# A change to a kernel

A Trainium2 kernel in raw Bass. Each change is traced through the code before it is run; then its result is given, and at the end why.

## The inputs

From the reference program:

~~~python
D_MODEL = 1024
BATCH = 1
SEQ = 1024
DEPTH = 1
CHUNK = 64
GDN_DK = 128
GDN_DV = 128
GDN_HEADS = D_MODEL // GDN_DV
GDN_QK_W = GDN_HEADS * GDN_DK
GDN_V_W = GDN_HEADS * GDN_DV
GDN_CONV = 4
GDN_CONV_W = 2 * GDN_QK_W + GDN_V_W
L2_EPS = 1e-6
RMS_EPS = 1e-6
SWA_HEAD_DIM = 64
SWA_Q_HEADS = D_MODEL // SWA_HEAD_DIM
SWA_KV_HEADS = 2
SWA_GROUP = SWA_Q_HEADS // SWA_KV_HEADS
SWA_Q_W = SWA_Q_HEADS * SWA_HEAD_DIM
SWA_KV_W = SWA_KV_HEADS * SWA_HEAD_DIM
WINDOW = 128
WIN_CHUNKS = WINDOW // CHUNK
N_BUCKETS = 32
MAX_DISTANCE = 128
PROJ_SIZES = (GDN_CONV_W, GDN_V_W, GDN_HEADS, GDN_HEADS, SWA_Q_W, SWA_KV_W, SWA_KV_W, D_MODEL, D_MODEL)
PROJ_WIDTH = sum(PROJ_SIZES)
N_GROUPS = 4
EXPERTS_PER_GROUP = 8
N_EXPERTS = N_GROUPS * EXPERTS_PER_GROUP
TOP_K = 2
EXPERT_FF = D_MODEL // 2
EXPERT_BLOCK = 256
LN_EPS = 1e-5
DEEPNORM_ALPHA = (2 * DEPTH) ** 0.25
DEEPNORM_BETA = (8 * DEPTH) ** -0.25
kernel_name = 'hybrid_gdn_swa_sink_hmoe_deepnorm_block'
~~~

The reference program's inputs, by name, type and shape:

~~~text
x: float32 [1, 1024, 1024]
c: float32 [1, 1024]
ln_in_g: float32 [1024]
ln_in_b: float32 [1024]
rel_bias: float32 [32, 16]
w_ada: float32 [1, 1024, 6144]
b_ada: float32 [1, 6144]
w_in: float32 [1, 1024, 7440]
conv_w: float32 [1, 4, 3072]
a_log: float32 [1, 8]
dt_bias: float32 [1, 8]
gdn_norm_w: float32 [1, 128]
sinks: float32 [1, 16]
w_out: float32 [1, 1024, 1024]
ln1_g: float32 [1, 1024]
ln1_b: float32 [1, 1024]
w_group: float32 [1, 1024, 4]
b_group: float32 [1, 4]
w_router: float32 [1, 1024, 32]
b_router: float32 [1, 32]
w_gate: float32 [1, 32, 1024, 512]
w_up: float32 [1, 32, 1024, 512]
w_down: float32 [1, 32, 512, 1024]
ln2_g: float32 [1, 1024]
ln2_b: float32 [1, 1024]
~~~

## The kernel

This version passes the check below. Parts that the changes do not touch are left out, as marked.

~~~python
from contextlib import ExitStack
import numpy as np
import concourse.bass as bass
from concourse import mybir
F32 = mybir.dt.float32
F16 = mybir.dt.float16
U32 = mybir.dt.uint32
I32 = mybir.dt.int32
ALU = mybir.AluOpType
ACT = mybir.ActivationFunctionType
X = mybir.AxisListType.X
P = 128
D = 1024
T = 1024
KC = D // P
TC = T // P
CHUNK = 64
H = 8
QH = 16
DH = 64
KEYS = 3 * CHUNK
# ... lines 22 to 27 left out
NB = 2 * T // P + E
# ... lines 29 to 32 left out
W_SCALE = 64.0
# ... lines 34 to 38 left out
for _name, _w in (("ident", P), ("ones", P), ("cum", P), ("chunk_ones", P), ("half", 2 * P), ("ident_chunk", CHUNK), ("mask_t", CHUNK),
# ... lines 40 to 57 left out
def constants():
# ... lines 59 to 68 left out
    put("half", np.concatenate([(i < CHUNK) * np.ones((1, P)), (i >= CHUNK) * np.ones((1, P))], 1))
# ... lines 70 to 78 left out
    put("token", n // 2 * P + n % 2 * T + i + 1.0)
# ... lines 80 to 91 left out
    def settle(self):
        self.eng.wait_ge(self.sem, self.base + self.n)
# ... lines 94 to 130 left out
def split_dense_high(nc, m, act, i, quarter=None):
    n = WIDE if i == 0 else 2 * P
    ks, done = (slice(0, KC), 4) if quarter is None else (slice(2 * quarter, 2 * quarter + 2), 1)
    act.wait_ge(m.w_in[i % 2], (i // 2 + 1) * 16 + (16 if i % 2 == 0 else 0))
    nc.scalar.activation(m.w16[:, i % 2, 0, ks, 0:n], m.w_ring[:, i % 2, ks, 0:n], ACT.Identity, scale=W_SCALE).then_inc(m.w_hi, done)
def split_dense_low(nc, m, dve, i, quarter=None):
    n = WIDE if i == 0 else 2 * P
    ks, done = (slice(0, KC), 4) if quarter is None else (slice(2 * quarter, 2 * quarter + 2), 1)
    dve.wait_ge(m.w_hi, 4 * i + (4 if quarter is None else quarter + 1))
    nc.vector.scalar_tensor_tensor(m.w16[:, i % 2, 1, ks, 0:n], m.w_ring[:, i % 2, ks, 0:n], W_SCALE, m.w16[:, i % 2, 0, ks, 0:n],
                                   ALU.mult, ALU.subtract).then_inc(m.w_lo, done)
# ... lines 142 to 145 left out
def split_gates_high(nc, m, act, n, js=slice(0, 3)):
    act.wait_ge(m.gate_in[n % 2], (n // 2 + 1) * 48)
    nc.scalar.activation(m.gate16[n % 2][:, js, 0], m.gate_ring[n % 2][:, js], ACT.Identity, scale=W_SCALE).then_inc(m.gate_hi, js.stop - js.start)
def split_gates_low(nc, m, dve, n, js=slice(0, 3)):
# ... lines 150 to 152 left out
def gate_products(nc, m, pe, n, j, first, end):
    for i in range(first, end):
        half, t = i // (3 * KC), i % (3 * KC)
        k, (wp, up) = t // 3, PASSES[t % 3]
        last = pe.matmul(m.ps[:, 2 * j + half, :], m.gate16[n % 2][:, j, wp, k, :], m.u[:, up, k, half * 512:half * 512 + 512],
# ... lines 158 to 160 left out
def prepare(nc, m, a):
# ... lines 162 to 164 left out
    with ExitStack() as ctx:
# ... lines 166 to 172 left out
        shift = m.sb("ln_minus_mean_rstd", [P, TC], ctx=ctx)
        stats = m.sb("ln_stats", [P, TC, 2, 6], ctx=ctx)
        std = m.sb("ln_std", [P, TC], ctx=ctx)
        eps = m.sb("ln_eps", [P, 1], ctx=ctx)
        sig_c = m.sb("sigmoid_c", [P, KC], ctx=ctx)
        one_sc = m.sb("one_plus_scale", [P, KC], ctx=ctx)
        u32 = m.sb("u_float32", [P, 4, 512], ctx=ctx)
        rel = m.sb("rel_bias", [BUCKETS, QH], ctx=ctx)
        rel_rows = m.sb("bias_by_distance", [QH, 320], ctx=ctx)
        mv, rstd = m.ln_mv, m.ln_rstd
        table_in, rest_in, vecs_in, small_in, x_in = m.sem("table_in"), m.sem("table_rest_in"), m.sem("vecs_in"), m.sem("small_in"), [m.sem(f"x_in{c}") for c in range(4)]
        wada_in = [m.sem(f"w_ada_in{n}") for n in range(len(GROUPED))]
        vecs_t, vecs_ok, sig_ok, silu_ok, ada_mm, part_ok, cols_mm = (m.sem(n) for n in (
            "vecs_transposed", "vecs_ready", "sig_c_ready", "silu_c_ready", "ada_summed", "ada_partial_ready", "ada_columns"))
        row_ok = [m.sem(f"ada_row_ready{n}") for n in range(2)]
        shift_ok = m.sem("ln_shift_ready")
        var_ok, std_ok, z_ok, ada_ok, zt = m.sem("var_ready"), m.sem("std_ready"), m.sem("z_ready"), m.sem("ada_ready"), m.sem("z_transposed")
        u32_even, u32_odd, hi_ok, ut_ok = m.sem("u_float32_even"), m.sem("u_float32_odd"), m.sem("u_high_ready"), m.sem("ut_ready")
        rel_in, bias_mm, bias_rows = m.sem("rel_bias_in"), m.sem("bias_rows_summed"), m.sem("bias_rows_copied")
        dve_p = m.sem("dve_steps_prepare")
        ps = m.ps
        w_view = a["w_ada"][0].rearrange("(k p) n -> p k n", p=P)
        x_view = a["x"][0].rearrange("(c p) d -> p c d", p=P)
        block = ctx.enter_context(nc.Block())
        @block.sync
        def _(sp):
# ... lines 199 to 209 stand in the diff
            load_dense(m, a, sp, 1)
            sp.wait_ge(bias_rows, 1)
            sp.dma_start(m.bias_dram.rearrange("i h x -> h i x"), rel_rows[:].rearrange("h (o x) -> h o x", o=1).to_broadcast([QH, COPIES, 320])
                         ).then_inc(m.bias_out, 16)
            sp.wait_ge(small_in, 16)
            sp.wait_ge(m.bias_out, 16)
        @block.tensor
        def _(pe):
# ... lines 218 to 223 left out
                pe.wait_ge(wada_in[k // 2 if k < 6 else k - 3], 16)
                for n in range(ON_TENSOR):
                    last = pe.matmul(ps[0:1, ROW[n], :], m.silu_c[:, k:k + 1], wada[:, k, n * 512:(n + 1) * 512], start=(k == 0), stop=(k == KC - 1))
                    if k == KC - 1:
                        last.then_inc(ada_mm, 1)
            def columns(n):
                pe.wait_ge(row_ok[n], 1)
                for j in range(4 * n, 4 * n + 4):
# ... lines 232 to 245 stand in the diff
                for t, (wp, up) in enumerate(PASSES):
                    last = pe.matmul(ps[:, half, :], m.w16[:, 0, wp, k, 0:P], m.u[:, up, k, half * 512:half * 512 + 512],
                                     start=(k == 0 and t == 0), stop=(k == KC - 1 and t == 2))
                if k == KC - 1:
                    last.then_inc(m.k_mm, 1)
# ... lines 251 to 267 stand in the diff
                if n == 8:
                    pe.wait_ge(rel_in, 16)
                    pe.wait_ge(rest_in, 16)
                    pe.matmul(ps[0:QH, 7, 0:320], rel[:], m.const("one_hot", BUCKETS), start=True, stop=True).then_inc(bias_mm, 1)
            for n in range(2 * KC - 4, 2 * KC):
                keys(n)
        @block.scalar
# ... lines 275 to 302 stand in the diff
            step(nc.vector.memset(eps[:], LN_EPS))
            dve.wait_ge(vecs_t, 1)
# ... lines 305 to 322 stand in the diff
                if k == 0:
                    last = nc.vector.tensor_scalar(part[:], piece, m.silu_c[:, 0:1], None, ALU.mult)
                else:
                    step.settle()
                    last = nc.vector.scalar_tensor_tensor(part[:], piece, m.silu_c[:, k:k + 1], part[:], ALU.mult, ALU.add)
                if k < KC - 1:
                    step(last)
            last.then_inc(part_ok, 1)
            dve.wait_ge(ada_mm, 2)
            nc.vector.tensor_copy(ada_row[:, 512:D], ps[0:1, ROW[1], :]).then_inc(row_ok[1], 1)
            dve.wait_ge(cols_mm, 1 + ON_TENSOR)
            step(nc.vector.tensor_tensor(ada[:], ps[:, 6, 0:2 * KC], m.vecs[:, 8:8 + 2 * KC], ALU.add))
            step.settle()
            step(nc.vector.tensor_scalar(one_sc[:], ada[:, KC:2 * KC], 1.0, None, ALU.add))
            step.settle()
            step(nc.vector.tensor_tensor(m.mod[:, 0, :], one_sc[:], m.vec("ln_in_g"), ALU.mult))
            step(nc.vector.tensor_tensor(m.mod[:, 1, :], one_sc[:], m.vec("ln_in_b"), ALU.mult))
# ... lines 340 to 359 stand in the diff
def attention(nc, m, a):
    QUADS = QH // 4
    STEPS = QUADS * TC
    DENSE = 3 * TC
    PER_UNIT = 14
    ENDS = {(3 * KC * (j + 1) - 1) // PER_UNIT: j for j in range(4)}
    SPLIT_AT = {first + q: (i, q) for i, first in ((3, 1), (4, TC), (5, 2 * TC), (6, 3 * TC)) for q in range(4)}
    with ExitStack() as ctx:
        w16 = m.w16
        qt = m.sb("q_transposed", [P, KC, T], ctx=ctx)
        kt = m.sb("k_transposed", [P, 2, CHUNK + T], ctx=ctx)
        vtok = m.sb("v_tokens", [P, TC + 1, P], ctx=ctx)
        bias = m.sb("bias", [P, QH, KEYS], ctx=ctx)
# ... lines 373 to 384 left out
        ps, sinks = m.ps, m.small[:, 16:32]
        place = lambda t: (t // TC, t % TC)
        side_rows = [slice(0, DH), slice(DH, P)]
        block = ctx.enter_context(nc.Block())
        @block.sync
        def _(sp):
            sp.wait_ge(m.bias_out, 16)
            for i in range(P // COPIES):
                sp.dma_start(bias[i * COPIES:(i + 1) * COPIES], bass.AP(tensor=m.bias_dram.tensor, offset=127 - i * COPIES,
# ... lines 394 to 398 left out
        def _(pe):
            def q_unit(n, first, end):
                j, half = n // 2, n % 2
# ... lines 402 to 409 left out
                for t in range(first, end):
                    k, (wp, up) = t // 3, PASSES[t % 3]
                    last = pe.matmul(ps[:, bank, :], w16[:, i % 2, wp, k, (j % 2) * P:(j % 2 + 1) * P],
                                     m.u[:, up, k, half * 512:half * 512 + 512], start=(t == 0), stop=(t == 3 * KC - 1))
# ... lines 414 to 440 left out
            def turn(t):
                pe.wait_ge(p_ok, t + 1)
                if t >= 1:
                    pe.wait_ge(pt_ok, t)
                for h in range(4):
                    for s in range(2):
                        at = (h % 2) * 2 * P + s * P
                        last = pe.transpose(ps[:, 4 + h // 2, at:at + P], pr[:, t % 2, h, s * P:(s + 1) * P], m.const("ident"))
                last.then_inc(p_t, 1)
# ... lines 450 to 472 left out
            for t in range(STEPS + 2):
# ... lines 474 to 478 left out
                if 1 <= t <= STEPS:
                    turn(t - 1)
                dense(t, 1)
        @block.scalar
        def _(act):
# ... lines 484 to 489 left out
            def keys(half):
                to = slice(CHUNK + half * 512, CHUNK + half * 512 + 512)
                act.wait_ge(k_mm, half + 1)
                nc.scalar.activation(kt[:, 0, to], ps[:, half, :], ACT.Identity, scale=1.0 / W_SCALE)
                for side in range(2):
                    last = nc.scalar.activation(kt[side_rows[side], 1, to], ps[side_rows[1 - side], half, :], ACT.Identity, scale=1.0 / W_SCALE)
                last.then_inc(k_ok, 1)
            def query(n):
                j, half = n // 2, n % 2
                bank = 4 + n if n < 4 else 2 + n % 2
                act.wait_ge(q_mm, n + 1)
                nc.scalar.activation(qt[:, j, half * 512:half * 512 + 512], ps[:, bank, :], ACT.Identity,
                                     scale=DH ** -0.5 / W_SCALE).then_inc(q_ok, 1)
            def exponentials(t):
                act.wait_ge(max_ok, t + 1)
                for h in range(4):
                    nc.scalar.activation(sp_[:, t % 2, h, :], sp_[:, t % 2, h, :], ACT.Exp, bias=neg_max[:, t % 2, h:h + 1],
                                         accum_out=sums[:, t % 2, h:h + 1])
                nc.scalar.activation(sink_exp[:, t % 2, :], sink_arg[:, t % 2, :], ACT.Exp).then_inc(exps, 1)
            def turn(t):
                act.wait_ge(p_t, t + 1)
                if t >= 2:
                    act.wait_ge(y_mm, t - 1)
                for pair in range(2):
                    last = nc.scalar.activation(pt[:, t % 2, 2 * pair:2 * pair + 2], ps[:, 4 + pair, :].rearrange("p (h s q) -> p h s q", h=2, s=2),
                                                ACT.Identity)
                last.then_inc(pt_ok, 1)
# ... lines 517 to 522 left out
            for t in range(STEPS + 1):
                if t < STEPS:
                    exponentials(t)
                if t >= 1:
                    turn(t - 1)
# ... lines 528 to 532 left out
        def _(dve):
            step = Steps(dve, dve_p)
            def mask(t):
# ... lines 536 to 542 left out
                for h in range(4):
                    at = (h // 2) * KEYS
                    last = nc.vector.tensor_tensor_reduce(out=sp_[:, t % 2, h, first:], in0=ps[:, h % 2, at + first:at + KEYS],
                                                          in1=bias[:, 4 * qd + h, first:], scale=1.0, scalar=-BIG, op0=ALU.add, op1=ALU.max,
# ... lines 547 to 552 left out
            def normalise(t):
# ... lines 554 to 557 left out
                step(nc.vector.reciprocal(r, r))
# ... lines 559 to 574 left out
            for c in range(TC):
                if c == 4:
                    split_dense_low(nc, m, dve, 1)
# ... lines 578 to 580 left out
            split_dense_low(nc, m, dve, 2)
            dve.wait_ge(bias_in, P // COPIES * 16)
            step(nc.vector.tensor_tensor(bias[:], bias[:], m.const("window").rearrange("p (o j) -> p o j", o=1).to_broadcast([P, QH, KEYS]), ALU.add))
            step.settle()
            for t in range(STEPS + 2):
# ... lines 586 to 591 left out
                if t in SPLIT_AT:
                    split_dense_low(nc, m, dve, *SPLIT_AT[t])
def project(nc, m, a):
# ... lines 595 to 600 left out
    with ExitStack() as ctx:
# ... lines 602 to 606 left out
        ssq = m.sb("k_square_sums", [1, T], ctx=ctx)
# ... lines 608 to 612 left out
        spare = m.early_work[:, 2 * (4 + T):]
# ... lines 614 to 618 left out
        eps = m.sb("norm_eps", [P, 1], ctx=ctx)
        tab, egl = m.tab, m.egl
        G, GC, NBETA, EKD, BG, BETA = range(6)
        ssq_in, ssq_t, root_ok, xa, beta_ok, ea_ok, y_ok, g_ok, sums_mm, exp_ok, tab_ok, gc_t, gc_row_ok, gc_out, eps_ok, late_out = (m.sem("scalars_" + n) for n in (
            "square_sums_in", "square_sums_turned", "roots", "softplus_arguments", "beta", "exp_a", "softplus_exps", "decays", "decay_sums", "exps",
            "decays_summed", "decays_turned", "decay_rows", "decay_rows_stored", "eps", "last_pieces_stored"))
        rows_in, z_in, z_ok, z_out = m.sem("ln_in_rows_in"), [m.sem("z_in0"), m.sem("z_in1")], m.sem("residual_ready"), [m.sem("residual_stored0"), m.sem("residual_stored1")]
        z_view = a["x"][0].rearrange("(c p) d -> p c d", p=P)
        res_view = m.res_dram.rearrange("(c p) d -> p c d", p=P)
        mm, copied, tap_ok, conv_ok, silu_ok, sq_ok, ssq_mm, ssq_ok, zeroed, dve_p = (m.sem(n) for n in (
# ... lines 629 to 631 left out
        m.conv_ok, m.silu_ok, m.late_out = conv_ok, silu_ok, late_out
        stored = [[m.sem(f"qkv_stored{side}{b}") for b in range(2)] for side in range(2)]
        ada_out, ssq_out, yb_out = [m.sem("ada_late_stored0"), m.sem("ada_late_stored1")], [m.sem("square_sums_stored0"), m.sem("square_sums_stored1")], m.sem("attention_stored")
        ps = m.ps
# ... lines 636 to 642 left out
        def _(sp):
# ... lines 644 to 681 left out
            for b in range(2):
                sp.wait_ge(silu_ok, 2 * POOLED + b + 1)
# ... lines 684 to 693 left out
            for half, rows_of in enumerate((slice(0, CHUNK), slice(CHUNK, P))):
# ... lines 695 to 702 left out
        def _(pe):
            def products(p):
                pe.wait_ge(m.w_lo, 4 * (FIRST + p + 1))
                for b in range(2):
                    if p >= 1:
                        pe.wait_ge(copied, p * 2 + b - 1)
                    for half in range(2):
                        for n in range(3 * KC):
                            k, (i, j) = n // 3, PASSES[n % 3]
                            last = pe.matmul(ps[:, 2 * b + half, :], w16[:, (FIRST + p) % 2, i, k, b * P:(b + 1) * P],
                                             m.u[:, j, k, half * 512:half * 512 + 512], start=(n == 0), stop=(n == 3 * KC - 1))
                    last.then_inc(mm, 1)
            def extras(p):
                if p in KEYED:
# ... lines 717 to 719 left out
                    for b in range(2):
                        for half in range(2):
                            last = pe.matmul(ps[0:1, 4 + 2 * b + half, :], m.const("ones")[:, 0:1], sq[:, b, half * 512:half * 512 + 512],
# ... lines 723 to 735 left out
                if p == 8:
                    pe.wait_ge(g_ok, 1)
                    for n, lhs in enumerate((m.const("cum"), m.const("chunk_ones"), m.const("half")[:, 0:P], m.const("half")[:, P:])):
# ... lines 739 to 752 left out
        def _(act):
# ... lines 754 to 757 left out
            def copy_out(p):
                for b in range(2):
# ... lines 760 to 762 left out
                    nc.scalar.activation(raw[:, b, 4:].rearrange("p (h t) -> p h t", h=2), ps[:, 2 * b:2 * b + 2, :],
                                         ACT.Identity, scale=1.0 / W_SCALE).then_inc(copied, 1)
                    act.wait_ge(copied, p * 2 + b + 1)
                    if p >= 1:
                        act.wait_ge(silu_ok, p * 2 + b - 1)
                    n = p * 2 + b
                    nc.scalar.activation(acc[:, b, :], raw[:, b, 4:4 + T], ACT.Identity, scale=conv[:, 3, n:n + 1]).then_inc(tap_ok, 1)
            def silus(p):
                for b in range(2):
# ... lines 772 to 774 left out
                    nc.scalar.activation(silu[:, p % 2, b, :], acc[:, b, :], ACT.Silu).then_inc(silu_ok, 1)
                if p in KEYED:
                    act.wait_ge(silu_ok, p * 2 + 2)
# ... lines 778 to 782 left out
            def sums(p):
                n = p - KEYED[0]
                act.wait_ge(ssq_mm, n + 1)
                for b in range(2):
                    if 2 * n + b >= 1:
                        act.wait_ge(ssq_out[1 - b], (n + b) * 16)
                    nc.scalar.activation(ssq[:].rearrange("p (h t) -> p h t", h=2), ps[0:1, 4 + 2 * b:6 + 2 * b, :], ACT.Identity
                                         ).then_inc(ssq_ok, 1)
            for p in range(PAIRS):
# ... lines 792 to 796 left out
                if p == 10:
                    act.wait_ge(gc_t, 1)
                    nc.scalar.activation(gc_rows[:, 1, :], ps[0:TC * H, 5, 0:P], ACT.Exp)
                    nc.scalar.activation(gc_rows[:, 0, :], ps[0:TC * H, 5, 0:P], ACT.Identity).then_inc(gc_row_ok, 1)
# ... lines 801 to 808 left out
                if p == 6:
                    act.wait_ge(xa, 2)
                    nc.scalar.activation(sc[:, 2], sc[:, 1], ACT.Exp, scale=-1.0).then_inc(y_ok, 1)
                if p == 10:
                    act.wait_ge(ssq_t, 1)
                    act.wait_ge(eps_ok, 1)
                    nc.scalar.activation(inv[:, 0], ps[:, 6, 0:TC * H].rearrange("p (h c) -> p c h", h=H), ACT.Sqrt, bias=eps[:, 0:1]).then_inc(root_ok, 1)
        @block.vector
        def _(dve):
            step = Steps(dve, dve_p)
            nc.vector.memset(raw[:, :, 0:4], 0.0).then_inc(zeroed, 1)
            def split_low(p):
                split_dense_low(nc, m, dve, FIRST + p)
            def convolve(p):
                for b in range(2):
                    n = p * 2 + b
                    dve.wait_ge(tap_ok, n + 1)
                    for t in range(3):
                        last = nc.vector.scalar_tensor_tensor(acc[:, b, :], raw[:, b, 1 + t:1 + t + T], conv[:, t, n:n + 1],
# ... lines 828 to 849 left out
            def log_decays():
# ... lines 851 to 853 left out
                step(nc.vector.reciprocal(sc[:, 3], sc[:, 3]))
# ... lines 855 to 880 left out
            def key_scalars():
                dve.wait_ge(root_ok, 1)
                step(nc.vector.reciprocal(inv[:, 0], inv[:, 0]))
# ... lines 884 to 896 left out
            def residual(c):
# ... lines 898 to 901 left out
                for h in range(2):
# ... lines 903 to 907 left out
                    nc.vector.tensor_tensor(z[:, h, :], z[:, h, :], rows[:, 1, h * 512:h * 512 + 512], ALU.add).then_inc(z_ok, 1)
            for p in range(PAIRS):
# ... lines 910 to 923 left out
                if p == 5:
                    nc.vector.memset(eps[:], NORM_EPS).then_inc(eps_ok, 1)
# ... lines 926 to 931 left out
        def _(pool):
            for p in range(POOLED):
                if 2 <= p < 2 + TC:
                    for h in range(2):
                        pool.wait_ge(z_ok, 2 * (p - 2) + h + 1)
# ... lines 937 to 946 left out
                for b in range(2):
                    n = p * 2 + b
                    pool.wait_ge(silu_ok, n + 1)
# ... lines 950 to 957 left out
def delta_rule(nc, m, a):
    with ExitStack() as ctx:
# ... lines 960 to 976 left out
        S = lambda name: sems[name]
# ... lines 978 to 984 left out
        ps = m.ps
        rows = [slice(0, CHUNK), slice(CHUNK, P)]
        ps4 = lambda b: ps[:, b, :].rearrange("p (h t) -> p h t", h=4)
        ps8 = lambda b: ps[:, b, :].rearrange("p (h t) -> p h t", h=H)
        part4 = lambda b, half: ps[:, b, half * 256:half * 256 + 256].rearrange("p (h t) -> p h t", h=4)
        heads = lambda g: slice(4 * g, 4 * g + 4)
        at8 = lambda h: slice(h * CHUNK, (h + 1) * CHUNK)
        at4 = lambda h, half=0: slice(half * 256 + (h % 4) * CHUNK, half * 256 + (h % 4 + 1) * CHUNK)
        wide4 = lambda h: slice((h % 4) * P, (h % 4 + 1) * P)
        qkv = m.qkv_dram.rearrange("n p t -> p n t")
        gc_view = m.gc_dram.rearrange("(c h) x t -> c h x t", c=TC)
        col = lambda c, j, hs=slice(0, H): tab[:, c, j, hs].rearrange("p (h o) -> p h o", o=1)
# ... lines 997 to 1001 left out
        def _(sp):
# ... lines 1003 to 1019 left out
            for b in range(2):
                sp.wait_ge(m.silu_ok, 2 * LAST_PAIR + b + 1)
# ... lines 1022 to 1032 left out
        def _(pe):
# ... lines 1034 to 1058 left out
            def turn(c):
                pe.wait_ge(S("t0_ok"), c + 1)
                if c >= 1:
                    pe.wait_ge(S("n_ok"), c * 10)
                for g in range(2):
                    for h in range(4 * g, 4 * g + 4):
                        for r in rows:
                            last = pe.matmul(ps[r, g, at4(h)], t_[r, h, :], m.const("ident_chunk")[r, :], start=True, stop=True)
                    last.then_inc(S("tt_mm"), 1)
# ... lines 1068 to 1135 left out
            for c in range(TC):
# ... lines 1137 to 1139 left out
                turn(c)
# ... lines 1141 to 1170 left out
        def _(act):
# ... lines 1172 to 1175 left out
            def solutions(c):
                act.wait_ge(S("u_mm"), c + 1)
                for g in range(2):
                    last = nc.scalar.activation(u[:, heads(g), :], ps4(4 + g), ACT.Identity)
                last.then_inc(S("u_ok"), 1)
                act.wait_ge(S("w_mm"), c + 1)
                for s in range(2):
                    last = nc.scalar.activation(wq[:, s, :, rows[s]], ps8(6 + s), ACT.Identity)
                last.then_inc(S("w_ok"), 1)
            def turn(c):
                for g in range(2):
                    act.wait_ge(S("tt_mm"), c * 2 + g + 1)
                    nc.scalar.activation(tt[:, heads(g), :], part4(g, 0), ACT.Identity).then_inc(S("tt0_ok"), 1)
            def level(c, k):
                for g in range(2):
                    act.wait_ge(S("n_mm"), c * 10 + 2 * (k - 1) + g + 1)
                    nc.scalar.activation(nsb[:, heads(g), :], part4(g, 0), ACT.Identity).then_inc(S("n_ok"), 1)
            def token_rows(c):
                for n, (dst, b, signal) in enumerate(((vt, 4, "v_ok"), (kt, 6, "k_ok"))):
# ... lines 1195 to 1197 left out
                    for g in range(2):
                        last = nc.scalar.activation(dst[:, heads(g), :], ps4(b + g), ACT.Identity)
                    last.then_inc(S(signal), 1)
            def output_rows(c, s):
                r = rows[1 - s]
                act.wait_ge(S("o_mm"), c * 2 + s + 1)
                nc.scalar.activation(orow[r].rearrange("p (b h) t -> p b (h t)", b=2), ps[r, 4 + 2 * s:6 + 2 * s, :], ACT.Identity
                                     ).then_inc(S("o_row_ok"), 1)
            def output(c):
                act.wait_ge(S("o_t"), c + 1)
                turned = ps[:, 6:8, :].rearrange("p b (h t) -> p (b h) t", h=4)
                for s in range(2):
                    last = nc.scalar.activation(m.o[:, :, c * P + s * CHUNK:c * P + (s + 1) * CHUNK], turned[:, :, rows[1 - s]], ACT.Identity)
                last.then_inc(S("o_ok"), 1)
            def last_rows(b):
                act.wait_ge(m.conv_ok, 2 * LAST_PAIR + b + 1)
                nc.scalar.activation(last_silu[:, b, :], acc[:, b, :], ACT.Silu).then_inc(m.silu_ok, 1)
            decays(0)
            for c in range(TC):
                if c >= 1:
                    solutions(c - 1)
                turn(c)
                for k in range(1, 5):
# ... lines 1221 to 1223 left out
                    if c == LAST - 1 and k < 4:
                        split_gates_high(nc, m, act, 0, slice(k - 1, k))
# ... lines 1226 to 1238 left out
        def _(dve):
# ... lines 1240 to 1299 left out
            def convolve_last(b, t):
                n = 2 * LAST_PAIR + b
                last = nc.vector.scalar_tensor_tensor(acc[:, b, :], raw[:, b, 1 + t:1 + t + T], conv[:, t, n:n + 1],
# ... lines 1303 to 1310 left out
            for c in range(TC):
# ... lines 1312 to 1318 left out
                if c == LAST - 1:
                    split_gates_low(nc, m, dve, 0, slice(0, 1))
# ... lines 1321 to 1327 left out
                if c == LAST - 1:
                    split_gates_low(nc, m, dve, 0, slice(1, 2))
# ... lines 1330 to 1334 left out
                if c == LAST - 1:
                    split_gates_low(nc, m, dve, 0, slice(2, 3))
# ... lines 1337 to 1370 left out
def merge(nc, m, a):
    LAST = H - 1
    with ExitStack() as ctx:
        m.gate_ring.append(m.sb("w_gates_ring1", [P, 3, KC, P], ctx=ctx))
        m.gate16.append(m.sb("w_gates_split1", [P, 3, 2, KC, P], F16, ctx=ctx))
        tiles = m.sb("attention_and_query_head", [P, 2, T], ctx=ctx)
        yb, qh = tiles[:, 0, :], tiles[:, 1, :]
        sq = m.sb("o_squares", [P, T], ctx=ctx)
        rms = m.sb("o_rms", [P, T], ctx=ctx)
        sig = m.sb("gate_sigmoids", [P, 3, T], ctx=ctx)
        part = m.sb("merged_part", [P, T], ctx=ctx)
# ... lines 1382 to 1388 left out
        stats = m.sb("ln1_stats", [P, 2, 6], ctx=ctx)
        mv = m.sb("ln1_mean_var", [P, 2], ctx=ctx)
        std = m.sb("ln1_std", [P, 1], ctx=ctx)
        rstd = m.sb("ln1_rstd", [P, 1], ctx=ctx)
# ... lines 1393 to 1399 left out
        squared, sq_ok, rms_mm, rms_ok, unit_ok, sig_ok, used, merged_ok, dve_p, eps_ok = (m.sem("merge_" + n) for n in (
            "squared", "squares", "rms_summed", "rms_ready", "unit_ready", "sigmoids", "gates_used", "ready", "dve_steps", "eps"))
        out_in, out_hi, out_lo = [m.sem(f"w_out_in{q}") for q in range(3)], m.sem("w_out_high_ready"), m.sem("w_out_low_ready")
        wr_in, y_mm, y_used, var_ok, std_ok, z1_ok, zt_mm, u2_ok, log_mm, log_ok, rows_in, z_free, u_ok, us_hi, us_lo = (m.sem("mix_" + n) for n in (
            "w_router_in", "summed", "used", "var_ready", "std_ready", "z1_ready", "u2_turned", "u2_turned_copied", "logits_summed", "logits_ready",
            "rows_in", "z_used", "u2_ready", "u2_high_ready", "u2_low_ready"))
        ps = m.ps
# ... lines 1407 to 1413 left out
        def out_ks(q):
            return slice(3 * q, min(3 * q + 3, KC))
# ... lines 1416 to 1460 left out
        def _(pe):
            def norms(n):
# ... lines 1463 to 1465 left out
                for half in range(2):
                    last = pe.matmul(ps[:, 6 + half, :], m.const("ones"), sq[:, half * 512:half * 512 + 512], start=True, stop=True)
# ... lines 1468 to 1477 left out
            def product(c, ks):
                if c >= 2:
                    pe.wait_ge(y_used, c - 1)
                for half in range(2):
                    for k in ks:
                        for wp, op in PASSES:
                            last = pe.matmul(ps[:, y_bank(c) + half, :], merged(k, op)[:, c * P:(c + 1) * P],
                                             m.w_out[:, wp, k, half * 512:half * 512 + 512], start=(k == 0 and wp == 0 and op == 0),
# ... lines 1486 to 1488 left out
            def turn(c):
                pe.wait_ge(u_ok, c + 1)
                if c >= 1:
                    pe.wait_ge(u2_ok, c)
                for k in range(KC):
                    last = pe.transpose(ps[:, 4 + k // 4, (k % 4) * P:(k % 4 + 1) * P], un[:, c % 2, k * P:(k + 1) * P], m.const("ident"))
                last.then_inc(zt_mm, 1)
# ... lines 1496 to 1509 left out
            for c in range(TC):
                if c < TC - 1:
                    product(c + 1, range(KC))
                turn(c)
# ... lines 1514 to 1517 left out
        def _(act):
            act.wait_ge(eps_ok, 1)
            def squares(n):
# ... lines 1521 to 1524 left out
                nc.scalar.activation(qh, qh, ACT.Square, scale=NORM_EPS ** 0.5 * P).then_inc(squared, 1)
            def roots(n):
                act.wait_ge(rms_mm, n + 1)
                if n >= 1:
                    act.wait_ge(unit_ok, n)
                nc.scalar.activation(halves(rms[:]), ps2(6), ACT.Sqrt, scale=1.0 / P, bias=rms_eps[:, 0:1]).then_inc(rms_ok, 1)
# ... lines 1531 to 1534 left out
            def sigmoids(n):
                for j in range(3):
                    if j == (2 if n == 0 else 1):
                        roots(n)
# ... lines 1539 to 1541 left out
                    nc.scalar.activation(halves(sig[:, j, :]), ps2(2 * j), ACT.Sigmoid, scale=1.0 / W_SCALE).then_inc(sig_ok, 1)
            def split_out_high(q):
                act.wait_ge(out_in[q], 16)
                nc.scalar.activation(m.w_out[:, 0, out_ks(q), :], out_piece(q), ACT.Identity, scale=W_SCALE).then_inc(out_hi, 1)
# ... lines 1546 to 1557 left out
            for c in range(TC):
                act.wait_ge(var_ok, c + 1)
                nc.scalar.activation(std[:], mv[:, 1:2], ACT.Sqrt, bias=ln_eps[:, 0:1]).then_inc(std_ok, 1)
# ... lines 1561 to 1563 left out
                nc.scalar.activation(us[:, c % 2, 0, :], un[:, c % 2, :], ACT.Identity).then_inc(us_hi, 1)
# ... lines 1565 to 1567 left out
                nc.scalar.activation(u2[:, c % 2].rearrange("p (h k) t -> p h (k t)", h=2), ps[:, 4:6, :], ACT.Identity).then_inc(u2_ok, 1)
        @block.vector
        def _(dve):
# ... lines 1571 to 1581 left out
            def gated(n):
                dve.wait_ge(rms_ok, n + 1)
                dve.wait_ge(sq_ok, n + 1)
                step(nc.vector.reciprocal(rms[:], rms[:]))
# ... lines 1586 to 1634 left out
            for c in range(TC):
# ... lines 1636 to 1643 left out
                for s in range(2):
                    step(nc.vector.bn_stats(stats[:, s, :], part[:, s * 512:(s + 1) * 512]))
                step.settle()
                nc.vector.bn_aggr(mv[:], stats[:]).then_inc(var_ok, 1)
                dve.wait_ge(std_ok, c + 1)
                step(nc.vector.reciprocal(rstd[:], std[:]))
                step.settle()
                nc.vector.tensor_scalar(m.z1[:, c, :], part[:], mv[:, 0:1], rstd[:, 0:1], ALU.subtract, ALU.mult).then_inc(z1_ok, 1)
# ... lines 1652 to 1666 left out
def route(nc, m, a):
    with ExitStack() as ctx:
# ... lines 1669 to 1694 left out
        ps = m.ps
# ... lines 1696 to 1728 left out
        def _(pool):
# ... lines 1730 to 1734 left out
            for s in range(2):
                pool.indirect_dma_start(m.xg[:, s].rearrange("p h d -> p (h d)"), None, m.u2_dram.rearrange("t h d -> t (h d)"),
                                        bass.IndirectOffsetOnAxis(ap=m.idx[:, s:s + 1], axis=0), bounds_check=T - 1, oob_is_err=False
                                        ).then_inc(m.x_in[s], 16)
# ... lines 1739 to 1830 left out
PIECES = tuple(kind + q for kind in KINDS for q in "01")
# ... lines 1832 to 1839 left out
def experts(nc, m, a, out):
    RING = 4
    HALF = KC // 2
    with ExitStack() as ctx:
        w16 = m.sb("w_gate_up_split", [P, 2, 2, KC, FF], F16, ctx=ctx)
        wd16 = m.sb("w_down_split", [P, 2, FF // P, D], F16, ctx=ctx)
        idx, xg, x_in = m.idx, m.xg, m.x_in
# ... lines 1847 to 1853 left out
        hi_ok, lo_ok, used = ({n: m.sem(f"moe_{n}_{what}") for n in PIECES} for what in ("high", "low", "used"))
        names = ("idx_ready row_ready x_turned x_hi x_lo silu hidden_summed hidden_hi hidden_ready hidden_turned hidden_copied y_ready").split()
        sems = {n: m.sem(f"moe_{n}") for n in names}
        S = lambda n: sems[n]
        y_stored = [m.sem("moe_y_stored0"), m.sem("moe_y_stored1")]
        sp_turns, pool_turns = m.sem("moe_sp_turns"), m.sem("moe_pool_turns")
        ps = m.ps
# ... lines 1861 to 1871 left out
        std = m.sb("ln2_std", [P, TC], ctx=ctx)
        rstd = m.sb("ln2_rstd", [P, TC], ctx=ctx)
        shift = m.sb("ln2_minus_mean_rstd", [P, TC], ctx=ctx)
        eps = m.sb("ln2_eps", [P, 1], ctx=ctx)
        mean_ok, std_ok, shift_ok, unit_ok, scaled_ok, added, sum_used, dve_p, act_p = (m.sem("combine_" + n) for n in (
# ... lines 1877 to 1939 left out
        def _(pool):
            def gather(i, s):
# ... lines 1942 to 1948 left out
                pool.indirect_dma_start(xg[:, s].rearrange("p h d -> p (h d)"), None, m.u2_dram.rearrange("t h d -> t (h d)"),
                                        bass.IndirectOffsetOnAxis(ap=idx[:, s:s + 1], axis=0), bounds_check=T - 1, oob_is_err=False
                                        ).then_inc(x_in[s], 16)
            def store(i, s):
# ... lines 1953 to 1961 left out
                pool.indirect_dma_start(m.y_dram, bass.IndirectOffsetOnAxis(ap=row[:, s:s + 1], axis=0), y[:, s, :], None,
                                        bounds_check=2 * T - 1, oob_is_err=False).then_inc(y_stored[s], 16)
# ... lines 1964 to 1977 left out
        def _(pe):
            def turn_x(i, s):
                n = i * 2 + s
                pe.wait_ge(x_in[s], (i + 1) * 16)
# ... lines 1982 to 2050 left out
        def _(act):
            def split_high(kind, i, s):
# ... lines 2053 to 2055 left out
                for q in "01":
# ... lines 2057 to 2059 left out
                    nc.scalar.activation(split(kind, 0, int(q)), staged(m, kind, int(q)), ACT.Identity, scale=W_SCALE).then_inc(hi_ok[kind + q], 1)
            def copy_x(i, s):
# ... lines 2062 to 2067 left out
                nc.scalar.activation(xt[:, s, 0].rearrange("p k t -> p (k t)"), half16(0), ACT.Identity).then_inc(S("x_hi"), 1)
# ... lines 2069 to 2077 left out
            def silu(i, s):
# ... lines 2079 to 2084 left out
                nc.scalar.activation(sg[:, s, :], ps[:, GU[s], :], ACT.Silu, scale=1.0 / W_SCALE).then_inc(S("silu"), 1)
            def hidden_high(i, s):
# ... lines 2087 to 2092 left out
                nc.scalar.activation(h16[:, s, 0, :], hid[:, s, :], ACT.Identity).then_inc(S("hidden_hi"), 1)
            def copy_hidden(i, s):
# ... lines 2095 to 2100 left out
                nc.scalar.activation(ht[:, s].rearrange("p h k t -> p (h k t)"), half16(GU[s]), ACT.Identity).then_inc(S("hidden_copied"), 1)
# ... lines 2102 to 2126 left out
            def moments(c):
                act.wait_ge(mean_ok, c + 1)
                nc.scalar.activation(square[:, c % 2, :], m.z1[:, c, :], ACT.Square, bias=mean[:, c:c + 1], accum_out=tot[:, 1, c:c + 1]).then_inc(act_p, 1)
                act.wait_ge(act_p, c + 1)
                nc.scalar.activation(std[:, c:c + 1], tot[:, 1, c:c + 1], ACT.Sqrt, scale=1.0 / D, bias=eps[:, 0:1]).then_inc(std_ok, 1)
            def unit(c):
                act.wait_ge(shift_ok, c + 1)
# ... lines 2134 to 2143 left out
        def _(dve):
            def split_low(kind, i, s, parts="01"):
                if not exists(i, s):
                    return
                for q in parts:
                    dve.wait_ge(hi_ok[kind + q], i * 2 + s + 1)
# ... lines 2150 to 2205 left out
            def scalars(c):
                dve.wait_ge(std_ok, c + 1)
                step(nc.vector.reciprocal(rstd[:, c:c + 1], std[:, c:c + 1]))
                step.settle()
                nc.vector.tensor_tensor(shift[:, c:c + 1], mean[:, c:c + 1], rstd[:, c:c + 1], ALU.mult).then_inc(shift_ok, 1)
            def scale(c):
# ... lines 2212 to 2223 left out
def build(nc, a, out):
    with ExitStack() as ctx:
        m = Memory(nc, ctx)
        m.ps = ctx.enter_context(nc.psum_tensor("ps", [P, 8, 512], F32))
# ... lines 2228 to 2245 left out
        with ExitStack() as mid:
# ... lines 2247 to 2249 left out
            m.silu_c = m.sb("silu_c", [P, KC], ctx=mid)
# ... lines 2251 to 2287 left out
            m.xg = late.enter_context(nc.sbuf_tensor("gathered", [P, 2, 2, D], F16, side="right"))
            m.idx = late.enter_context(nc.sbuf_tensor("slot_token_now", [P, 2], U32, side="right"))
            m.x_in = [nc.alloc_semaphore(name=f"moe_x_in{s}") for s in range(2)]
# ... lines 2291 to 2314 left out
~~~

## The check

Each version is built for the chip and then run in the instruction-level simulator with its race detector on. The run must end, and the outputs must be finite and agree with the reference within bounds. A version can fail by a data race, a semaphore race, a deadlock, NaN or inf, wrong values, a read of memory that it has not written, or a refusal by the build. The simulator fills memory that was never written with NaN and refuses most reads of bytes that still belong to an earlier tile. The race detector takes semaphore waits and drains, with what follows from them, as order. Queue order serves between TensorE's matmuls and transposes, except in the row-tile case below; on another engine it does not order a compute instruction's write after an earlier compute instruction's read, whatever the distance. It also counts as data races, when nothing orders them, two engines on one PSUM bank and 32-partition quadrant, reads included; two matmuls from different row tiles of one tiling mode into one bank and quadrant; and two Pool instructions in which different Q7 cores both read or both write the same 16 partitions, the cores being counted from each operand's start partition. A wait on an engine's compute instruction covers its earlier compute instructions. Most reads of SBUF or PSUM bytes last written under another tensor's name are refused, padding included.

## Change 1, to the kernel above

~~~diff
--- before.py
+++ after.py
@@ -199,11 +199,11 @@
             sp.dma_start(m.table[:, 0:2 * P], a["table"][:, 0:2 * P]).then_inc(table_in, 16)
             sp.dma_start(vec_rows[:], a["vectors"]).then_inc(vecs_in, 16)
             sp.dma_start(conv_rows[:], a["conv_rows"]).then_inc(vecs_in, 16)
-            for c in range(4):
-                sp.dma_start(x[:, 2 * c:2 * c + 2, :], x_view[:, 2 * c:2 * c + 2, :]).then_inc(x_in[c], 16)
             for n, ks in enumerate(GROUPED):
                 sp.dma_start(wada[:, ks[0]:ks[-1] + 1, :], w_view[:, ks[0]:ks[-1] + 1, 0:2 * D]).then_inc(wada_in[n], 16)
             load_dense(m, a, sp, 0)
+            for c in range(4):
+                sp.dma_start(x[:, 2 * c:2 * c + 2, :], x_view[:, 2 * c:2 * c + 2, :]).then_inc(x_in[c], 16)
             sp.dma_start(m.small[:], a["small"].to_broadcast([P, 72])).then_inc(small_in, 16)
             sp.dma_start(rel[:], a["rel_bias"]).then_inc(rel_in, 16)
             sp.dma_start(m.table[:, 2 * P:], a["table"][:, 2 * P:]).then_inc(rest_in, 16)
@@ -232,14 +232,16 @@
                     last = pe.transpose(ps[:, 6, j:j + 1], ada_row[0:1, j * P:(j + 1) * P], m.const("ident")[0:1, 0:1])
                 last.then_inc(cols_mm, 1)
             def turn(n):
-                k, half = n // 2, n % 2
+                k, half = n % KC, n // KC
+                if k == 0:
+                    pe.wait_ge(z_ok, 4 * (half + 1))
                 if n >= 4:
                     pe.wait_ge(hi_ok, n - 3)
                 for c in range(4):
                     last = pe.transpose(ps[:, 2 + n % 4, c * P:(c + 1) * P], x[:, 4 * half + c, k * P:(k + 1) * P], m.const("ident"))
                 last.then_inc(zt, 1)
             def keys(n):
-                k, half = n // 2, n % 2
+                k, half = n % KC, n // KC
                 if n == 0:
                     pe.wait_ge(m.w_lo, 4)
                 pe.wait_ge(ut_ok, n + 1)
@@ -251,17 +253,14 @@
             pe.wait_ge(silu_ok, 1)
             for k in range(KC):
                 ada(k)
-                if k == KC - 3:
-                    pe.wait_ge(z_ok, TC)
-                    for n in range(3):
-                        turn(n)
             pe.wait_ge(part_ok, 1)
             for j in range(KC):
                 last = pe.matmul(ps[:, 6, KC + j:KC + j + 1], part[:, j * P:(j + 1) * P], m.const("ones")[:, 0:1], start=True, stop=True)
             last.then_inc(cols_mm, 1)
             for n in range(ON_TENSOR):
                 columns(n)
-            turn(3)
+            for n in range(4):
+                turn(n)
             for n in range(4, 2 * KC):
                 turn(n)
                 keys(n - 4)
@@ -275,28 +274,38 @@
         def _(act):
             act.wait_ge(vecs_ok, 1)
             nc.scalar.activation(sig_c[:], m.vec("c"), ACT.Sigmoid).then_inc(sig_ok, 1)
-            act.wait_ge(var_ok, 1)
-            nc.scalar.activation(std[:], mv[:, :, 1], ACT.Sqrt, bias=eps[:, 0:1]).then_inc(std_ok, 1)
-            act.wait_ge(shift_ok, 1)
-            for c in range(TC):
-                nc.scalar.activation(x[:, c, :], x[:, c, :], ACT.Identity, scale=rstd[:, c:c + 1], bias=shift[:, c:c + 1]).then_inc(z_ok, 1)
+            def roots(half):
+                cs = slice(4 * half, 4 * half + 4)
+                act.wait_ge(var_ok, half + 1)
+                nc.scalar.activation(std[:, cs], mv[:, cs, 1], ACT.Sqrt, bias=eps[:, 0:1]).then_inc(std_ok, 1)
+            def tokens(half):
+                act.wait_ge(shift_ok, half + 1)
+                for c in range(4 * half, 4 * half + 4):
+                    nc.scalar.activation(x[:, c, :], x[:, c, :], ACT.Identity, scale=rstd[:, c:c + 1], bias=shift[:, c:c + 1]).then_inc(z_ok, 1)
             act.wait_ge(ada_mm, 1)
             nc.scalar.copy(ada_row[:, 0:512], ps[0:1, ROW[0], :]).then_inc(row_ok[0], 1)
             split_dense_high(nc, m, act, 0)
+            roots(0)
+            tokens(0)
             act.wait_ge(ada_ok, 1)
             for n in range(2 * KC):
-                k, half = n // 2, n % 2
-                if half == 0:
+                k, half = n % KC, n // KC
+                cols = slice(half * 512, half * 512 + 512)
+                if n == 4:
+                    roots(1)
+                if n == 6:
+                    tokens(1)
+                if n % 2 == 0:
                     act.wait_ge(zt, n + 1)
                     if n >= 4:
                         act.wait_ge(ut_ok, n - 3)
                     nc.scalar.activation(u32[:, n % 4, :], ps[:, 2 + n % 4, :], ACT.Identity,
                                          scale=m.mod[:, 0, k:k + 1], bias=m.mod[:, 1, k:k + 1]).then_inc(u32_even, 1)
-                    nc.scalar.activation(m.u[:, 0, k, 0:512], ps[:, 2 + n % 4, :], ACT.Identity,
+                    nc.scalar.activation(m.u[:, 0, k, cols], ps[:, 2 + n % 4, :], ACT.Identity,
                                          scale=m.mod[:, 0, k:k + 1], bias=m.mod[:, 1, k:k + 1]).then_inc(hi_ok, 1)
                 else:
-                    act.wait_ge(u32_odd, k + 1)
-                    nc.scalar.copy(m.u[:, 0, k, 512:T], u32[:, n % 4, :]).then_inc(hi_ok, 1)
+                    act.wait_ge(u32_odd, n // 2 + 1)
+                    nc.scalar.copy(m.u[:, 0, k, cols], u32[:, n % 4, :]).then_inc(hi_ok, 1)
         @block.vector
         def _(dve):
             step = Steps(dve, dve_p)
@@ -305,18 +314,22 @@
             nc.vector.tensor_copy(m.vecs[:], ps[:, 0, 0:VEC_N + 96]).then_inc(vecs_ok, 1)
             dve.wait_ge(sig_ok, 1)
             nc.vector.tensor_tensor(m.silu_c[:], sig_c[:], m.vec("c"), ALU.mult).then_inc(silu_ok, 1)
-            for c in range(TC):
-                dve.wait_ge(x_in[c // 2], 16)
-                for s in range(2):
-                    step(nc.vector.bn_stats(stats[:, c, s, :], x[:, c, s * 512:(s + 1) * 512]))
-            step.settle()
-            for c in range(TC):
-                last = nc.vector.bn_aggr(mv[:, c, :], stats[:, c, :, :])
-            last.then_inc(var_ok, 1)
-            dve.wait_ge(std_ok, 1)
-            step(nc.vector.reciprocal(rstd[:], std[:]))
-            step.settle()
-            nc.vector.scalar_tensor_tensor(shift[:], mv[:, :, 0], -1.0, rstd[:], ALU.mult, ALU.mult).then_inc(shift_ok, 1)
+            def moments(half):
+                for c in range(4 * half, 4 * half + 4):
+                    dve.wait_ge(x_in[c // 2], 16)
+                    for s in range(2):
+                        step(nc.vector.bn_stats(stats[:, c, s, :], x[:, c, s * 512:(s + 1) * 512]))
+                step.settle()
+                for c in range(4 * half, 4 * half + 4):
+                    last = nc.vector.bn_aggr(mv[:, c, :], stats[:, c, :, :])
+                last.then_inc(var_ok, 1)
+            def shifts(half):
+                cs = slice(4 * half, 4 * half + 4)
+                dve.wait_ge(std_ok, half + 1)
+                step(nc.vector.reciprocal(rstd[:, cs], std[:, cs]))
+                step.settle()
+                nc.vector.scalar_tensor_tensor(shift[:, cs], mv[:, cs, 0], -1.0, rstd[:, cs], ALU.mult, ALU.mult).then_inc(shift_ok, 1)
+            dve.wait_ge(silu_ok, 1)
             for k in range(KC):
                 dve.wait_ge(wada_in[k // 2 if k < 6 else k - 3], 16)
                 piece = wada[:, k, ON_TENSOR * 512:]
@@ -340,20 +353,25 @@
             step.settle()
             nc.vector.tensor_tensor(m.mod[:, 1, :], m.mod[:, 1, :], ada[:, 0:KC], ALU.add).then_inc(ada_ok, 1)
             dve.wait_ge(ada_ok, 1)
+            moments(0)
+            shifts(0)
+            split_dense_low(nc, m, dve, 0)
             for n in range(2 * KC):
-                k, half = n // 2, n % 2
-                if half == 0:
+                k, half = n % KC, n // KC
+                if n == 2:
+                    moments(1)
+                if n == 6:
+                    shifts(1)
+                if n % 2 == 0:
                     dve.wait_ge(zt, n + 2)
-                    nc.vector.tensor_scalar(u32[:, n % 4 + 1, :], ps[:, 3 + n % 4, :], m.mod[:, 0, k:k + 1], m.mod[:, 1, k:k + 1],
+                    nc.vector.tensor_scalar(u32[:, n % 4 + 1, :], ps[:, 3 + n % 4, :], m.mod[:, 0, k + 1:k + 2], m.mod[:, 1, k + 1:k + 2],
                                             ALU.mult, ALU.add).then_inc(u32_odd, 1)
-                    dve.wait_ge(u32_even, k + 1)
+                    dve.wait_ge(u32_even, n // 2 + 1)
                 else:
-                    dve.wait_ge(u32_odd, k + 1)
+                    dve.wait_ge(u32_odd, n // 2 + 1)
                 dve.wait_ge(hi_ok, n + 1)
                 nc.vector.tensor_tensor(m.u[:, 1, k, half * 512:half * 512 + 512], u32[:, n % 4, :], m.u[:, 0, k, half * 512:half * 512 + 512],
                                         ALU.subtract).then_inc(ut_ok, 1)
-                if n == 1:
-                    split_dense_low(nc, m, dve, 0)
                 if n == 9:
                     dve.wait_ge(bias_mm, 1)
                     nc.vector.tensor_copy(rel_rows[:], ps[0:QH, 7, 0:320]).then_inc(bias_rows, 1)
~~~

### Trace

1. Hunks in order.
 - sync: the four `x` loads (`x_in[0..3]`) move behind the `wada` loads and `load_dense(0)`.
 - tensor: `turn` and `keys` take `k, half = n % KC, n // KC`. `turn` waits `z_ok` 4 or 8 at k == 0.
 - tensor main: turns 0..2 leave the `ada` loop, and with them the wait `z_ok >= TC`. Turns 0..3 follow `columns`.
 - scalar: `roots(half)` and `tokens(half)` replace the single passes over `std` and `x`. Half 0 comes before `ada_ok`; half 1 comes at n == 4 and n == 6. `cols` indexes `m.u`.
 - vector: `moments` and `shifts` work per half, after `ada_ok` and at n == 2 and n == 6. A wait on `silu_ok` is added, `split_dense_low(0)` precedes the loop, and `m.mod` is read at `k + 1`.

2. Sync. `x` is read first in `moments(0)`, behind `x_in[c // 2] >= 16` for c = 0..3, then in `moments(1)` behind `x_in[2]` and `x_in[3]`. Each semaphore belongs to one DMA, so 16 means landed. The body of `load_dense` is left out; it fills the first ring slot, and the printed lines show no consumer it could depend on.

3. Removed vector work before `part`. The old `step.settle()` calls after the statistics covered the write of `m.silu_c`. Is `tensor_scalar(part, piece, m.silu_c[:, 0:1])` now a read of an unfinished write? The Trainium skill's VectorE page warns that a [P,1] operand written by the previous instruction is read stale. The new `dve.wait_ge(silu_ok, 1)` stands exactly between them, and it also covers the earlier `vecs` copy and the `eps` memset.

4. Start-up cycle check.
 - PE runs `ada(0..7)` and gives `ada_mm` 2, then waits `part_ok`, which DVE gives without needing `x`.
 - `columns(0)` needs `row_ok[0]`: ACT gives it after `ada_mm >= 1`. `columns(1)` needs `row_ok[1]`: DVE gives it after `ada_mm >= 2`.
 - DVE passes `1 + ON_TENSOR` on `cols_mm`, forms `mod`, gives `ada_ok`, then runs `moments(0)` and gives `var_ok` 1.
 - ACT, after `split_dense_high(0)` (`w_hi` 4), runs `roots(0)` and gives `std_ok` 1. DVE `shifts(0)` gives `shift_ok` 1. ACT `tokens(0)` gives `z_ok` 4.
 - PE `turn(0)` proceeds. `split_dense_low(0)` needs only `w_hi` 4 and gives `w_lo` 4 for `keys(0)`. The chain is acyclic.

5. Statistics data.
 - `roots(0)` reads `mv[:, 0:4, 1]` and `eps` behind `var_ok >= 1`, which sits on the last `bn_aggr` and covers its predecessors.
 - In `shifts(0)` DVE rereads its own `mv`; `std_ok >= 1` came from an ACT instruction behind `var_ok`, so the order holds transitively.
 - `rstd` to `shift` has `step.settle()`.
 - `tokens` overwrites `x[:, c]` behind `shift_ok`, later than every `bn_stats` read of that half.
 - Half 1 writes `mv`, `std`, `rstd` and `shift` columns 4..7 only, disjoint from those ACT reads for half 0.

6. Banks at `turn(n)`: bank 2 + n % 4. Banks 2..5 for n = 0..3 now come after both `columns`, hence after both row copies, so any `ROW` bank among them is free. `turn(4)` rewrites bank 2 behind `hi_ok >= 1`: the ACT instruction with that increment is the second read of the bank, and covers the first. `turn(5)` rewrites bank 3 behind `hi_ok >= 2`: ACT's odd copy waited `u32_odd >= 1`, which is DVE's read of bank 3. `turn(8)` rewrites bank 2 behind `hi_ok >= 5`. `turn(15)` rewrites bank 5 behind `hi_ok >= 12`, where ACT index 11 followed `u32_odd >= 6`, DVE's read at n = 10.

7. Ring `u32`, four slots.
 - ACT n = 4 writes slot 0 behind `ut_ok >= 1`, the subtraction that read it.
 - DVE n = 4 writes slot 1, last read by ACT's copy 1 and by DVE's own subtraction 1. Does queue order alone guard the latter? No: at n = 3 DVE waited `u32_odd >= 2`, incremented at n = 2 after subtraction 1, and this covers it. `hi_ok >= 4` covers ACT's copy.
 - The inserted statistics change none of these waits. The last case, n = 14, writes slot 3 behind `u32_odd >= 7` from n = 13, covering subtraction 11.

8. Indices. At even n, k is 0, 2, 4 or 6, so `k + 1` is at most 7 and n + 1 lies in the same half. `m.mod[:, 0, k + 1:k + 2]` therefore matches the column block transposed by `turn(n + 1)`. Counts `n // 2 + 1` run 1..8 for `u32_even` and `u32_odd`, each incremented once per even n. All 16 (k, half) blocks of `m.u` are written once.

9. Could the half 1 work deadlock in the loop?
 - DVE at n = 2 runs `moments(1)`, giving `var_ok` 2, with only `x_in` needed.
 - ACT at n = 4 runs `roots(1)`, giving `std_ok` 2.
 - DVE at n = 5 needs `hi_ok` 6 from ACT n = 5, which needs `u32_odd` 3 from DVE n = 4, which needs `zt` 6: `turn(5)` behind `keys(0)`, `ut_ok` 1. All are available.
 - DVE n = 6: `shifts(1)` gives `shift_ok` 2. ACT n = 6: `tokens(1)` gives `z_ok` 8.
 - DVE n = 6 then needs `zt` 8: `turn(7)` behind `hi_ok` 4 and `keys(2)` (`ut_ok` 3). PE `turn(8)` comes after that and finds `z_ok` 8 reachable.
 The order of requests is consistent, so no cycle forms.

10. Tail of the loop. DVE n = 14 needs `zt` 16; `turn(15)` follows `keys(10)`, which needs `ut_ok` 11, already given. At n = 9 DVE waits `bias_mm`; PE issues it after `turn(8)` and `keys(4)` (`ut_ok` 5). No dependence on n = 9 results exists.

11. `keys` accumulation. Bank 0 takes n = 0..7 with `start` at k == 0, t == 0 and `k_mm` 1 at n = 7. Bank 1 takes n = 8..15 and `k_mm` 2 at n = 15. Attention's `keys(half)` waits `half + 1`, which fits. Each group has its own bank, so `start` clears nothing of the other. `ut_ok >= n + 1` covers both planes of `m.u`, since DVE waited `hi_ok >= n + 1` first.

12. `z_ok` at `turn(0)`: only ACT increments it, in order, so 4 means chunks 0..3, and `half * 4 + c` reads just these. `turn(8)` reads chunks 4..7 behind 8. `turn(9..15)` follow on the same engine.

13. Operand legality: every instruction keeps its engine, dtypes and memories; only slices narrow or shift. `mv[:, cs, 1]` is a strided fp32 read in SBUF, aligned to its element. No allocation changes.

14. Weighing: no fault was found. The riskiest new access is PE's read of `x` chunks 4..7 in `turn(8)` while the normalisation has been pushed into the loop; `pe.wait_ge(z_ok, 4 * (half + 1))` closes it, and step 9 shows it is reached. The next riskiest, `silu_c` read by DVE, is closed by `dve.wait_ge(silu_ok, 1)`. Forecast: the version should pass.

Verdict before the run: it passes the check (chance of passing: 92 in 100).

### Result

The version passed the check. It also gave the right result on a Trainium2 chip.

## Why change 1 passed

A near version failed with a data race:

~~~text
RaceCondition: Single-core race (core 0)
READ(silu_c) without proper synchronization with prior op WRITE(silu_c) which is DVE instruction #3, but this READ is only synchronized with DVE instructions through #2.
Prior Instruction I-346 : DVE TensorTensor wait:S[sig_c_ready]>=1 out=[dt.float32@silu_c_set:[[8, 128], [1, 8]]] in=[dt.float32@sigmoid_c_set:[[8, 128], [1, 8]], dt.float32@vector_columns_set:[[185, 128], [1, 8]]] op=AluOpType.mult  update:S[silu_c_ready]++1
[cut]
~~~

From that version to this one:

~~~diff
--- before.py
+++ after.py
@@ -275,8 +275,9 @@
             act.wait_ge(vecs_ok, 1)
             nc.scalar.activation(sig_c[:], m.vec("c"), ACT.Sigmoid).then_inc(sig_ok, 1)
-            def tokens(half):
+            def roots(half):
                 cs = slice(4 * half, 4 * half + 4)
                 act.wait_ge(var_ok, half + 1)
                 nc.scalar.activation(std[:, cs], mv[:, cs, 1], ACT.Sqrt, bias=eps[:, 0:1]).then_inc(std_ok, 1)
+            def tokens(half):
                 act.wait_ge(shift_ok, half + 1)
                 for c in range(4 * half, 4 * half + 4):
@@ -285,4 +286,5 @@
             nc.scalar.copy(ada_row[:, 0:512], ps[0:1, ROW[0], :]).then_inc(row_ok[0], 1)
             split_dense_high(nc, m, act, 0)
+            roots(0)
             tokens(0)
             act.wait_ge(ada_ok, 1)
@@ -291,4 +293,6 @@
                 cols = slice(half * 512, half * 512 + 512)
                 if n == 4:
+                    roots(1)
+                if n == 6:
                     tokens(1)
                 if n % 2 == 0:
@@ -326,4 +330,5 @@
                 step.settle()
                 nc.vector.scalar_tensor_tensor(shift[:, cs], mv[:, cs, 0], -1.0, rstd[:, cs], ALU.mult, ALU.mult).then_inc(shift_ok, 1)
+            dve.wait_ge(silu_ok, 1)
             for k in range(KC):
                 dve.wait_ge(wada_in[k // 2 if k < 6 else k - 3], 16)
@@ -352,8 +357,10 @@
             shifts(0)
             split_dense_low(nc, m, dve, 0)
-            moments(1)
-            shifts(1)
             for n in range(2 * KC):
                 k, half = n % KC, n // KC
+                if n == 2:
+                    moments(1)
+                if n == 6:
+                    shifts(1)
                 if n % 2 == 0:
                     dve.wait_ge(zt, n + 2)
~~~

The easiest place to break was `m.silu_c`. In the starting kernel, the layer-norm statistics stood between its write and the loop that forms `part`. Their `step.settle()` waited on DVE instructions issued later than the `silu_c` write, so that write was covered. Change 1 moves the statistics behind `ada_ok`, and those waits leave with them. `dve.wait_ge(silu_ok, 1)` restores the order before `tensor_scalar(part[:], piece, m.silu_c[:, 0:1], ...)`.

The near version lacks that line. Its message names the `TensorTensor` write I-346, DVE instruction #3, and a read covered only through #2. The reading instruction is cut off; it is likely the k = 0 product on DVE, the first unprotected reader. PE has its own `pe.wait_ge(silu_ok, 1)`.

The message shows the rule that the check applies: a read must be synchronized with the earlier write, on the same engine too. The Trainium skill's VectorE page gives the reason on the chip: the DRAIN does not make a same-engine read-after-write safe, and a [P,1] operand written by the op just before was measured stale without a semaphore.

The other new order holds too. `pe.wait_ge(z_ok, 4 * (half + 1))` makes `turn(8)` wait for all of `x`. `shifts(1)` at n == 6 needs only `roots(1)`, which ACT issues at n == 4, so no cycle forms.

The trace in hindsight. The forecast was right. Step 3 decided it: it listed the waits that leave with the statistics, asked about `m.silu_c`, and closed the question with the line the near version lacks. Step 2 rested partly on the unprinted body of `load_dense`, and step 6 on the unprinted values of `ROW`, though its argument holds for any of them. The pass settles, for this program, the doubts on cycles in steps 4 and 9 and on the reuse of `u32` slots and banks in steps 6 and 7.

To carry over. When a block is moved away from between a write and a read on the same VectorE queue, list the settles that leave with it and find a semaphore wait that still covers the earlier write, above all for a [P,1] scalar operand.
